# Hand-ordered prologue: first layer norm, PE warm-up transposes and the first weight chunks pinned into a fixed per-engine order

A Trainium2 kernel in Tile, reviewed for correctness before it was run.

## The reference

~~~python
import jax, jax.numpy as jnp
from jax import lax
import numpy as np
D_MODEL = 1024
BATCH = 1
SEQ = 512
DEPTH = 2
POOL_GROUPS = 4
POOL_GROUP_DIM = 64
POOL_WINDOWS = (2, 4, 8, 16)
D_POOL = POOL_GROUPS * POOL_GROUP_DIM
D_CONV = 256
CONV_WIDTH = 31
N_HEADS = 8
N_KV_HEADS = 2
HEAD_DIM = 64
D_ATTN = N_HEADS * HEAD_DIM
D_KV = N_KV_HEADS * HEAD_DIM
IDX_HEADS = 8
IDX_DIM = 64
TOPK_MAX = 256
Q_BLOCK = 128
ROPE_THETA = 10000.0
N_BRANCH = 3
IN_SIZES = (D_POOL, 2 * D_CONV, D_ATTN, D_KV, D_KV, IDX_HEADS * IDX_DIM, IDX_DIM, IDX_HEADS, N_BRANCH * D_MODEL)
D_IN = sum(IN_SIZES)
D_FF = 2816
FFN_CONV_WIDTH = 3
LN_EPS = 1e-5
DEEPNORM_ALPHA = (2 * DEPTH) ** 0.25
DEEPNORM_BETA = (8 * DEPTH) ** -0.25
kernel_name = "hybrid_pool_conformer_dsa_gated_deepnorm"
def layer_norm(x, g, b):
    xf = x.astype(jnp.float32)
    mu = jnp.mean(xf, axis=-1, keepdims=True)
    var = jnp.mean(jnp.square(xf - mu), axis=-1, keepdims=True)
    y = (xf - mu) * lax.rsqrt(var + LN_EPS) * g.astype(jnp.float32) + b.astype(jnp.float32)
    return y.astype(x.dtype)
def rope(x, positions):
    half = x.shape[-1] // 2
    inv_freq = ROPE_THETA ** (-jnp.arange(half, dtype=jnp.float32) / half)
    ang = positions.astype(jnp.float32)[..., None] * inv_freq
    cos = jnp.cos(ang)[:, :, None, :]
    sin = jnp.sin(ang)[:, :, None, :]
    xf = x.astype(jnp.float32)
    x1, x2 = xf[..., :half], xf[..., half:]
    return jnp.concatenate([x1 * cos - x2 * sin, x2 * cos + x1 * sin], axis=-1).astype(x.dtype)
def causal_dwconv(x, w, b):
    k, c = w.shape
    y = lax.conv_general_dilated(
        x, w[:, None, :].astype(x.dtype), window_strides=(1,), padding=[(k - 1, 0)],
        dimension_numbers=('NWC', 'WIO', 'NWC'), feature_group_count=c)
    return y + b
def split_cols(z, sizes):
    out, off = [], 0
    for s in sizes:
        out.append(z[..., off:off + s])
        off += s
    return out
def pool_mixer(u, pool_w, pool_scale):
    B, L, _ = u.shape
    uf = u.astype(jnp.float32).reshape(B, L, POOL_GROUPS, POOL_GROUP_DIM)
    cs0 = jnp.pad(jnp.cumsum(uf, axis=1), ((0, 0), (1, 0), (0, 0), (0, 0)))
    t = jnp.arange(L)
    pooled = []
    for g, win in enumerate(POOL_WINDOWS):
        start = jnp.maximum(t + 1 - win, 0)
        s = cs0[:, 1:, g] - cs0[:, start, g]
        cnt = (t + 1 - start).astype(jnp.float32)[None, :, None]
        pooled.append(s / cnt)
    mixed = jnp.stack(pooled, axis=2) - uf
    y = jnp.einsum('blgc,gcd->blgd', mixed, pool_w.astype(jnp.float32))
    return (y.reshape(B, L, D_POOL) * pool_scale.astype(jnp.float32)).astype(u.dtype)
def conformer_conv(u, dw_w, dw_b, ln_g, ln_b, w_pw):
    a, gate = jnp.split(u, 2, axis=-1)
    h = a * jax.nn.sigmoid(gate)
    h = causal_dwconv(h, dw_w, dw_b)
    h = jax.nn.silu(layer_norm(h, ln_g, ln_b))
    return h @ w_pw
def dsa_attention(q, k, v, q_idx, k_idx, w_idx):
    B, L = q.shape[0], q.shape[1]
    topk = min(TOPK_MAX, L // 4)
    n_blk = L // Q_BLOCK
    group = N_HEADS // N_KV_HEADS
    key_pos = jnp.arange(L)
    k_idx_f = k_idx.astype(jnp.float32)
    def block(i):
        q0 = i * Q_BLOCK
        qpos = q0 + jnp.arange(Q_BLOCK)
        qb = lax.dynamic_slice_in_dim(q, q0, Q_BLOCK, axis=1)
        qib = lax.dynamic_slice_in_dim(q_idx, q0, Q_BLOCK, axis=1).astype(jnp.float32)
        wib = lax.dynamic_slice_in_dim(w_idx, q0, Q_BLOCK, axis=1).astype(jnp.float32)
        logits = jnp.einsum('bqhd,bsd->bqsh', qib, k_idx_f)
        score = jnp.einsum('bqsh,bqh->bqs', jax.nn.relu(logits), wib)
        causal = key_pos[None, :] <= qpos[:, None]
        score = jnp.where(causal[None], score, -jnp.inf)
        _, idx = lax.top_k(score, topk)
        valid = idx <= qpos[None, :, None]
        k_sel = jax.vmap(lambda kk, ii: kk[ii])(k, idx)
        v_sel = jax.vmap(lambda vv, ii: vv[ii])(v, idx)
        qg = qb.reshape(B, Q_BLOCK, N_KV_HEADS, group, HEAD_DIM).astype(jnp.float32)
        s = jnp.einsum('bqngd,bqknd->bngqk', qg, k_sel.astype(jnp.float32)) * (HEAD_DIM ** -0.5)
        s = jnp.where(valid[:, None, None], s, -jnp.inf)
        p = jax.nn.softmax(s, axis=-1)
        o = jnp.einsum('bngqk,bqknd->bqngd', p, v_sel.astype(jnp.float32))
        return o.reshape(B, Q_BLOCK, D_ATTN).astype(q.dtype)
    out = lax.map(block, jnp.arange(n_blk))
    return out.transpose(1, 0, 2, 3).reshape(B, L, D_ATTN)
def token_mix(h, positions, w_in, b_in, pool_w, pool_scale, w_pool_out, conv_dw_w, conv_dw_b,
              conv_ln_g, conv_ln_b, w_conv_out, w_attn_out, w_o):
    B, L, _ = h.shape
    z = h @ w_in + b_in
    u_pool, u_conv, q, k, v, qi, ki, wi, gates = split_cols(z, IN_SIZES)
    q = rope(q.reshape(B, L, N_HEADS, HEAD_DIM), positions)
    k = rope(k.reshape(B, L, N_KV_HEADS, HEAD_DIM), positions)
    v = v.reshape(B, L, N_KV_HEADS, HEAD_DIM)
    qi = rope(qi.reshape(B, L, IDX_HEADS, IDX_DIM), positions) * (IDX_DIM ** -0.5)
    ki = rope(ki[:, :, None, :], positions)[:, :, 0, :]
    wi = wi * (IDX_HEADS ** -0.5)
    y_pool = pool_mixer(u_pool, pool_w, pool_scale) @ w_pool_out
    y_conv = conformer_conv(u_conv, conv_dw_w, conv_dw_b, conv_ln_g, conv_ln_b, w_conv_out)
    y_attn = dsa_attention(q, k, v, qi, ki, wi) @ w_attn_out
    g = jax.nn.sigmoid(gates.astype(jnp.float32)).reshape(B, L, N_BRANCH, D_MODEL).astype(h.dtype)
    merged = g[:, :, 0] * y_pool + g[:, :, 1] * y_conv + g[:, :, 2] * y_attn
    return merged @ w_o
def conv_ffn(h, w_up, ffn_dw_w, ffn_dw_b, w_down):
    u = causal_dwconv(h @ w_up, ffn_dw_w, ffn_dw_b)
    gate, val = jnp.split(u, 2, axis=-1)
    return (jax.nn.silu(gate) * val) @ w_down
def setup_inputs(seed: int = 0) -> dict:
    key = jax.random.key(seed)
    ks = jax.random.split(key, 24)
    f32 = jnp.float32
    def nrm(k, shape, scale):
        return jax.random.normal(k, shape, f32) * scale
    return {
        "x": nrm(ks[0], (BATCH, SEQ, D_MODEL), 1.0),
        "positions": jnp.broadcast_to(jnp.arange(SEQ, dtype=jnp.int32), (BATCH, SEQ)),
        "ln_in_g": 1.0 + nrm(ks[1], (D_MODEL,), 0.02),
        "ln_in_b": nrm(ks[2], (D_MODEL,), 0.02),
        "w_in": nrm(ks[3], (DEPTH, D_MODEL, D_IN), D_MODEL ** -0.5),
        "b_in": nrm(ks[4], (DEPTH, D_IN), 0.02),
        "pool_w": nrm(ks[5], (DEPTH, POOL_GROUPS, POOL_GROUP_DIM, POOL_GROUP_DIM), POOL_GROUP_DIM ** -0.5),
        "pool_scale": 1.0 + nrm(ks[6], (DEPTH, D_POOL), 0.1),
        "w_pool_out": nrm(ks[7], (DEPTH, D_POOL, D_MODEL), D_POOL ** -0.5),
        "conv_dw_w": nrm(ks[8], (DEPTH, CONV_WIDTH, D_CONV), CONV_WIDTH ** -0.5),
        "conv_dw_b": nrm(ks[9], (DEPTH, D_CONV), 0.02),
        "conv_ln_g": 1.0 + nrm(ks[10], (DEPTH, D_CONV), 0.02),
        "conv_ln_b": nrm(ks[11], (DEPTH, D_CONV), 0.02),
        "w_conv_out": nrm(ks[12], (DEPTH, D_CONV, D_MODEL), D_CONV ** -0.5),
        "w_attn_out": nrm(ks[13], (DEPTH, D_ATTN, D_MODEL), D_ATTN ** -0.5),
        "w_o": nrm(ks[14], (DEPTH, D_MODEL, D_MODEL), DEEPNORM_BETA * D_MODEL ** -0.5),
        "ln1_g": 1.0 + nrm(ks[15], (DEPTH, D_MODEL), 0.02),
        "ln1_b": nrm(ks[16], (DEPTH, D_MODEL), 0.02),
        "w_up": nrm(ks[17], (DEPTH, D_MODEL, 2 * D_FF), D_MODEL ** -0.5),
        "ffn_dw_w": nrm(ks[18], (DEPTH, FFN_CONV_WIDTH, 2 * D_FF), FFN_CONV_WIDTH ** -0.5),
        "ffn_dw_b": nrm(ks[19], (DEPTH, 2 * D_FF), 0.02),
        "w_down": nrm(ks[20], (DEPTH, D_FF, D_MODEL), DEEPNORM_BETA * D_FF ** -0.5),
        "ln2_g": 1.0 + nrm(ks[21], (DEPTH, D_MODEL), 0.02),
        "ln2_b": nrm(ks[22], (DEPTH, D_MODEL), 0.02),
    }
def reference(x, positions, ln_in_g, ln_in_b, w_in, b_in, pool_w, pool_scale, w_pool_out,
              conv_dw_w, conv_dw_b, conv_ln_g, conv_ln_b, w_conv_out, w_attn_out, w_o,
              ln1_g, ln1_b, w_up, ffn_dw_w, ffn_dw_b, w_down, ln2_g, ln2_b):
    h = layer_norm(x, ln_in_g, ln_in_b)
    for l in range(DEPTH):
        mix = token_mix(h, positions, w_in[l], b_in[l], pool_w[l], pool_scale[l], w_pool_out[l],
                        conv_dw_w[l], conv_dw_b[l], conv_ln_g[l], conv_ln_b[l], w_conv_out[l],
                        w_attn_out[l], w_o[l])
        h = layer_norm(DEEPNORM_ALPHA * h + mix, ln1_g[l], ln1_b[l])
        ffn = conv_ffn(h, w_up[l], ffn_dw_w[l], ffn_dw_b[l], w_down[l])
        h = layer_norm(DEEPNORM_ALPHA * h + ffn, ln2_g[l], ln2_b[l])
    return h
_drawn_inputs = setup_inputs
def setup_inputs(seed=0):
    import zlib
    import numpy as np
    out = dict(_drawn_inputs(seed))
    spreads = {}
    factors = {'b_in': 6.55,
     'conv_dw_b': 8.0,
     'conv_ln_g': 21.873,
     'conv_ln_b': 21.798,
     'ffn_dw_b': 6.624,
     'pool_scale': 3.387}
    for name, (base, spread) in spreads.items():
        noise = np.random.default_rng([zlib.crc32(name.encode()), seed]).standard_normal(out[name].shape)
        drawn = base * np.exp(spread * noise) if base else spread * noise
        out[name] = __import__('jax').numpy.asarray(drawn.astype(out[name].dtype))
    for name, factor in factors.items():
        out[name] = (out[name] * factor).astype(out[name].dtype)
    return out
~~~

## The kernel before

This version passed the check below.

Parts that the change does not touch are left out, as marked.

~~~python
from contextlib import ExitStack
import concourse.bass as bass
import concourse.tile as tile
from concourse import mybir
from concourse.masks import make_identity
from concourse._compat import with_exitstack
F32 = mybir.dt.float32
F32R = mybir.dt.float32r
I32 = mybir.dt.int32
AF = mybir.ActivationFunctionType
ALU = mybir.AluOpType
PSUM = bass.MemoryType.PSUM
P = 128
D = 1024
L = 512
NB = 4
KT = 8
DEPTH = 2
ALPHA = float((2 * DEPTH) ** 0.25)
EPS = 1e-5
NH = 8
WINS = (2, 4, 8, 16)
CW = 31
D_FF = 2816
NF = D_FF // P
TOPK = 128
FILL = -3.0e38
CFILL = -1.0e38
PO_B = 0
PO_PS = 41
PO_CW = 43
PO_CB = 105
PO_CG = 107
PO_CLB = 109
PO_FW = 111
PO_FB = 243
PO_LN = 287
NPAR = 367
N_CHUNK = 123
NSPLIT = {"mix": 3, "ffn": 3}
LAG = 2
MIX_SIDE = range(24, 42, 2)
ISSUE_ORDER = mybir.DependencyInfo(mybir.DependencyClass.NoSync, mybir.DependencyReason.DATA)
SIDE = 4
LN_POOL = ()
TAIL = 3
PI = 3.141592653589793
class Weights:
    def __init__(self, tc, w, raw_pool, split_pool, look, nchunk):
        self.tc, self.nc, self.w = tc, tc.nc, w
        self.raw_pool, self.split_pool = raw_pool, split_pool
        self.look = look
        self.n = nchunk
        self.emitted = 0
        self.used = 0
        self.ready = []
        self.side = set()
    def emit(self, upto):
        nc = self.nc
        while self.emitted < min(upto, self.n):
            raw = self.raw_pool.tile([P, D], F32, name="w_raw", tag="w_raw")
            nc.sync.dma_start(out=raw, in_=self.w[self.emitted])
            hi = self.split_pool.tile([P, D], F32R, name="w_hi", tag="w_hi")
            lo = self.split_pool.tile([P, D], F32R, name="w_lo", tag="w_lo")
            with self.tc.high_priority():
                nc.scalar.activation(hi, raw, AF.Copy)
                eng = nc.gpsimd if self.emitted in self.side else nc.vector
                for c in range(2 if self.emitted in self.side else 1):
                    cs = slice(512 * c, 512 * c + 512) if self.emitted in self.side else slice(0, D)
                    eng.tensor_tensor(out=lo[:, cs], in0=raw[:, cs], in1=hi[:, cs].bitcast(F32),
                                      op=ALU.subtract)
            self.ready.append((hi, lo))
            self.emitted += 1
    def take(self, look=None):
        self.emit(self.used + 1 + (self.look if look is None else look))
        self.used += 1
        return self.ready.pop(0)
@with_exitstack
def trunk_kernel(ctx, tc, x, positions, w, poolw, params, lnv, cons, out):
    nc = tc.nc
    V, A, G, T = nc.vector, nc.scalar, nc.gpsimd, nc.tensor
    const = ctx.enter_context(tc.tile_pool(name="const", bufs=1))
    ps = ctx.enter_context(tc.tile_pool(name="ps", bufs=1, space=PSUM))
    gb_pool = ctx.enter_context(tc.tile_pool(name="gb", bufs=4))
    raw_pool = ctx.enter_context(tc.tile_pool(name="wr", bufs=2))
    split_pool = ctx.enter_context(tc.tile_pool(name="wsp", bufs=4))
    sm = ctx.enter_context(tc.tile_pool(name="sm", bufs=4))
    W = Weights(tc, w, raw_pool, split_pool, 2, DEPTH * N_CHUNK)
    BANKS = {"a": 3, "s": 2, "p": 2, "v": 1}
    def bank(tag="a"):
        return ps.tile([P, 512], F32, name=f"pb_{tag}", tag=tag, bufs=BANKS[tag])
    def g_slot(dt=F32):
        return gb_pool.tile([P, L], dt, name="gbt", tag="gb")
    def split_lo(lo, src, hi, eng=None):
        (eng or V).tensor_tensor(out=lo, in0=src, in1=hi.bitcast(F32), op=ALU.subtract)
    h = const.tile([P, NB, D], F32, name="h")
    xv = x[0].rearrange("(b p) d -> p b d", p=P)
    par = const.tile([P, DEPTH, NPAR], F32, name="par")
    nc.scalar.dma_start(out=par[:, 0, PO_LN:NPAR], in_=params[:, 0, PO_LN:NPAR])
    for b in range(NB):
        nc.sync.dma_start(out=h[:, b, :], in_=xv[:, b, :])
    nc.sync.dma_start(out=par[:, 0, 0:PO_LN], in_=params[:, 0, 0:PO_LN])
    nc.sync.dma_start(out=par[:, 1, 0:PO_LN], in_=params[:, 1, 0:PO_LN])
    ident = const.tile([P, P], F32, name="ident")
    make_identity(nc, ident)
    cst = const.tile([P, 37], F32, name="cst")
    nc.scalar.dma_start(out=cst, in_=cons)
    half_par = const.tile([P, DEPTH, 45], F32, name="half_par")
    mhalf = const.tile([P, 1], F32, name="mhalf")
    V.memset(mhalf, -0.5)
    tri = const.tile([P, P], F32, name="tri")
    G.memset(tri, 0.0)
    G.affine_select(out=tri, in_=tri, pattern=[[-1, P]], compare_op=ALU.is_ge,
                    fill=FILL, base=0, channel_multiplier=1)
    ctri = const.tile([P, P], F32, name="ctri")
    G.memset(ctri, 0.0)
    G.affine_select(out=ctri, in_=ctri, pattern=[[-1, P]], compare_op=ALU.is_ge,
                    fill=CFILL, base=0, channel_multiplier=1)
    hT_hi = const.tile([P, KT, L], F32R, name="hT_hi")
    hT_lo = const.tile([P, KT, L], F32R, name="hT_lo")
    cosT = const.tile([P, L], F32, name="cosT")
    sinT = const.tile([P, L], F32, name="sinT")
    def load_gb(i, c, after=None):
        gb = []
        for v in range(2):
            t = g_slot()
            if after is not None:
                V.tensor_copy(t[:, 0:1], after)
            nc.scalar.dma_start(out=t, in_=lnv[i, v:v + 1, c * 512:(c + 1) * 512].to_broadcast([P, 512]))
            gb.append(t)
        return gb
    class Norm:
        def __init__(self, i, last=False):
            self.i, self.last = i, last
            self.gb = [load_gb(i, c) for c in range(2)] if last else None
            self.st = [None] * NB
            self.tr = [None] * NB
        def stats(self, b, c):
            if c == 0:
                self.st[b] = sm.tile([P, 2, 6], F32, name="ln_st")
            V.bn_stats(self.st[b][:, c, :], h[:, b, c * 512:(c + 1) * 512])
        def apply(self, b):
            mv = sm.tile([P, 2], F32, name="ln_mv")
            V.bn_aggr(mv, self.st[b])
            ve = sm.tile([P, 1], F32, name="ln_ve")
            V.tensor_scalar(ve, mv[:, 1:2], EPS, None, op0=ALU.add)
            rs = sm.tile([P, 1], F32, name="ln_rs")
            G.tensor_tensor(out=rs, in0=ve, in1=mhalf, op=ALU.pow)
            if self.last:
                for c in range(2):
                    lo = (256 if b == NB - 1 else 512) if c == 0 else 0
                    hb = h[:, b, c * 512:(c + 1) * 512]
                    if lo:
                        hp = hb[:, 0:lo]
                        V.tensor_scalar(hp, hp, mv[:, 0:1], rs, op0=ALU.subtract, op1=ALU.mult)
                        G.tensor_tensor(out=hp, in0=hp, in1=self.gb[c][0][:, 0:lo], op=ALU.mult)
                        G.tensor_tensor(out=hp, in0=hp, in1=self.gb[c][1][:, 0:lo], op=ALU.add)
                    if lo < 512:
                        hv = hb[:, lo:512]
                        V.scalar_tensor_tensor(out=hv, in0=hv, scalar=mv[:, 0:1], in1=self.gb[c][0][:, lo:512],
                                               op0=ALU.subtract, op1=ALU.mult)
                        V.scalar_tensor_tensor(out=hv, in0=hv, scalar=rs, in1=self.gb[c][1][:, lo:512],
                                               op0=ALU.mult, op1=ALU.add)
                    nc.sync.dma_start(out=out[0, b * P:(b + 1) * P, c * 512:(c + 1) * 512], in_=hb)
                return
            for half in range(2):
                hb = h[:, b, half * 512:(half + 1) * 512]
                V.tensor_scalar(hb, hb, mv[:, 0:1], rs, op0=ALU.subtract, op1=ALU.mult)
                pt = bank("a")
                for k in range(4):
                    self.tr[b] = T.transpose(pt[:, k * P:(k + 1) * P], hb[:, k * P:(k + 1) * P], ident)
                y = g_slot().rearrange("p (k t) -> p k t", k=4)
                for k in range(4):
                    p0 = PO_LN + self.i * 16 + half * 4 + k
                    if k == 3:
                        V.tensor_scalar(y[:, k, :], pt[:, k * P:(k + 1) * P], par[:, 0, p0:p0 + 1],
                                        par[:, 0, p0 + 8:p0 + 9], op0=ALU.mult, op1=ALU.add)
                        continue
                    A.activation(y[:, k, :], pt[:, k * P:(k + 1) * P], AF.Identity,
                                 bias=par[:, 0, p0 + 8:p0 + 9], scale=par[:, 0, p0:p0 + 1])
                hi = hT_hi[:, half * 4:half * 4 + 4, b * P:(b + 1) * P]
                lo = hT_lo[:, half * 4:half * 4 + 4, b * P:(b + 1) * P]
                A.activation(hi, y, AF.Copy)
                split_lo(lo, y, hi, G if half in LN_POOL else V)
        def residual(self, c):
            gb = load_gb(self.i, c, hT_lo[:, KT - 1, L - 1:L].bitcast(F32))
            def block(b, behind=None):
                hb = h[:, b, c * 512:(c + 1) * 512]
                m = G.tensor_tensor(out=hb, in0=hb, in1=gb[0], op=ALU.mult)
                if behind is not None:
                    tc.add_manual_dep(m.ins, behind.ins.name, ISSUE_ORDER)
                G.tensor_tensor(out=hb, in0=hb, in1=gb[1], op=ALU.add)
            return block
    class Head:
        def __init__(self, c0s):
            self.c0s = c0s
            self.wts = None
        def block(self, b):
            if self.wts is None:
                n = len(self.c0s)
                self.wts = [W.take(look=n - 1 - i) for i in range(n)]
                self.os = [bank(t) for t, _ in zip(("v", "s", "s"), self.c0s)]
            if b % 2 == 1:
                for o, wt, c0 in zip(self.os, self.wts, self.c0s):
                    in_part(o, wt, c0, max(c0, (b - 1) * P), (b + 1) * P)
    def setup():
        norm = Norm(0)
        for b in range(NB):
            for c in range(2):
                norm.stats(b, c)
            norm.apply(b)
            mix_head.block(b)
        V.tensor_scalar(half_par[:, :, 0:41], par[:, :, PO_B:PO_B + 41], 0.5, None, op0=ALU.mult)
        V.tensor_scalar(half_par[:, :, 41:45], par[:, :, PO_CG:PO_CG + 4], 0.5, None, op0=ALU.mult)
        with tc.tile_pool(name="rt", bufs=1) as rt:
            sel = rt.tile([P, NB, NB, 32], F32R, name="sel")
            G.tensor_copy(sel, ident.rearrange("p (b f) -> p b f", b=NB).unsqueeze(2).to_broadcast([P, NB, NB, 32]))
            pi = rt.tile([P, P], I32, name="pi")
            for b in range(NB):
                nc.sync.dma_start(out=pi[32 * b:32 * b + 32, :],
                                    in_=positions[:, b * P:(b + 1) * P].to_broadcast([32, P]))
            both = rt.tile([P, 2, P], F32, name="both")
            ang, cang = both[:, 0, :], both[:, 1, :]
            V.tensor_scalar(ang, pi, cst[:, 0:1], None, op0=ALU.mult)
            n = rt.tile([P, P], F32, name="n")
            magic = 12582912.0
            V.tensor_scalar(n, ang, 1.0 / (2 * PI), magic, op0=ALU.mult, op1=ALU.add)
            V.tensor_scalar(n, n, magic, None, op0=ALU.subtract)
            for c in (6.28125, 0.00193023681640625, 5.066394805908203e-06,
                      2 * PI - 6.28125 - 0.00193023681640625 - 5.066394805908203e-06):
                V.scalar_tensor_tensor(out=ang, in0=n, scalar=-c, in1=ang, op0=ALU.mult, op1=ALU.add)
            V.tensor_scalar(ang, ang, 3.1415925, -3.1415925, op0=ALU.min, op1=ALU.max)
            V.scalar_tensor_tensor(out=cang, in0=ang, scalar=-1.0, in1=ang, op0=ALU.mult, op1=ALU.min)
            V.tensor_scalar(cang, cang, PI / 2, None, op0=ALU.add)
            A.activation(both, both, AF.Sin)
            b_hi = rt.tile([P, 2, P], F32R, name="b_hi")
            b_lo = rt.tile([P, 2, P], F32R, name="b_lo")
            A.activation(b_hi, both, AF.Copy)
            split_lo(b_lo, both, b_hi)
            for half in range(2):
                o = bank("p").rearrange("p (b v t) -> p b v t", b=2, v=2)
                for b in range(2):
                    w = sel[:, 2 * half + b].rearrange("p r f -> p (r f)")
                    T.matmul(o[:, b], w, b_hi, start=True, stop=False)
                    T.matmul(o[:, b], w, b_lo, start=False, stop=True)
                ts = slice(2 * half * P, 2 * half * P + 2 * P)
                A.activation(sinT[:, ts].rearrange("p (b t) -> p b t", b=2), o[:, :, 0], AF.Copy, scale=cst[:, 1:2])
                V.tensor_copy(cosT[:, ts].rearrange("p (b t) -> p b t", b=2), o[:, :, 1])
        return norm
    def proj(o, wt, col, xs, kts, behind=None):
        hi, lo = wt
        xh, xl = xs
        n = len(kts)
        for i, (wc, xc) in enumerate(kts):
            wh = hi[:, col + wc:col + wc + P]
            wl = lo[:, col + wc:col + wc + P]
            mm = T.matmul(o, wh, xh(xc), start=(i == 0), stop=False)
            if behind is not None and i == 4:
                tc.add_manual_dep(mm.ins, behind.ins.name, ISSUE_ORDER)
            T.matmul(o, wh, xl(xc), start=False, stop=False)
            T.matmul(o, wl, xh(xc), start=False, stop=(i == n - 1))
    def in_part(o, wt, c0, a, b, behind=None):
        proj(o[:, a - c0:b - c0], wt, 0,
             (lambda k: hT_hi[:, k, a:b], lambda k: hT_lo[:, k, a:b]),
             [(k * P, k) for k in range(KT)], behind)
    def in_tile(c0=0, tag="a", behind=None):
        wt = W.take()
        o = bank(tag)
        in_part(o, wt, c0, c0, L, behind)
        return o
    def down_proj(nk, lhs, ln, head):
        lh, ll = lhs
        norm = Norm(*ln)
        npair = nk // 2
        for s in range(2):
            po = [bank(t) for t in (("a", "a", "a", "v"), ("s", "s", "p", "p"))[s]]
            def mm(b, wt, kp, a):
                k = 2 * kp + a
                wh = wt[0][:, a * 512:(a + 1) * 512]
                wl = wt[1][:, a * 512:(a + 1) * 512]
                first = T.matmul(po[b], lh(k, b), wh, start=(k == 0), stop=False)
                T.matmul(po[b], lh(k, b), wl, start=False, stop=False)
                T.matmul(po[b], ll(k, b), wh, start=False, stop=(k == nk - 1))
                return first
            def finish(b):
                hv = h[:, b, s * 512:(s + 1) * 512]
                V.scalar_tensor_tensor(out=hv, in0=hv, scalar=ALPHA, in1=po[b],
                                       op0=ALU.mult, op1=ALU.add)
                norm.stats(b, s)
                if s == 1:
                    norm.apply(b)
            nt = TAIL if s == 1 else 0
            if nt:
                W.side.update(range(W.used + npair - 1, W.used + npair + SIDE))
            for kp in range(npair - nt):
                wt = W.take()
                for a in range(2):
                    for b in range(NB):
                        mm(b, wt, kp, a)
                        if s == 0 and kp == npair - 1 and a == 1:
                            finish(b)
            if nt:
                wts = [W.take(look=nt - 1 - i) for i in range(nt)]
                W.emit(W.used + 4 - nt)
                for b in range(NB):
                    for i in range(nt):
                        for a in range(2):
                            first = mm(b, wts[i], npair - nt + i, a)
                            if i == a == 0 and b >= LAG and norm.tr[b - LAG] is not None:
                                tc.add_manual_dep(first.ins, norm.tr[b - LAG].ins.name, ISSUE_ORDER)
                    finish(b)
        if head is not None:
            for b in range(NB):
                head.block(b)
        return norm
    def mix(l, head, prev, ln, nxt):
        es = ExitStack()
        with es:
            mp = es.enter_context(tc.tile_pool(name=f"mix{l}", bufs=1))
            def slot(tag, bufs, dt=F32, shape=None, name=None):
                return mp.tile(shape or [P, L], dt, name=name or tag, tag=tag, bufs=bufs)
            def q_slot(tag, dt=F32R):
                return slot(tag, {"qa": 6, "qb": 4, "qc": 4}[tag], dt)
            def t_slot(dt=F32):
                return slot("t", 4, dt)
            def u_slot(dt=F32):
                return slot("u", 3, dt)
            def p_slot(dt=F32):
                return slot("part", 9, dt, [P, 528])
            def c_slot(dt=F32):
                return slot("cv", 4, dt, [P, 544])
            def pb(ct):
                return par[:, l, PO_B + ct:PO_B + ct + 1]
            def hb(ct):
                return half_par[:, l, ct:ct + 1]
            bga, bgb = [], []
            W.side.update(l * N_CHUNK + i for i in MIX_SIDE)
            def pump(q, n):
                while q and n > 0:
# ... lines 340 to 348 left out
            def swapped(t, c0, slot_s):
                n = L - c0
                sw = slot_s()
                for r in range(4):
                    nc.sync.dma_start(out=sw[32 * r:32 * r + 32, 0:n],
                                      in_=t[32 * (r ^ 1):32 * (r ^ 1) + 32, 0:n])
                G.tensor_tensor(out=sw[:, 0:n], in0=sw[:, 0:n], in1=sinT[:, c0:L], op=ALU.mult)
                return sw[:, 0:n]
            def rotate(o, bias, c0, slot_s):
                n = L - c0
                t = t_slot()
                A.activation(t[:, 0:n], o[:, 0:n], AF.Identity, bias=bias)
                V.scalar_tensor_tensor(out=o[:, 0:n], in0=o[:, 0:n], scalar=bias, in1=cosT[:, c0:L],
                                       op0=ALU.add, op1=ALU.mult)
                sw = swapped(t, c0, slot_s)
                V.tensor_tensor(out=o[:, 0:n], in0=o[:, 0:n], in1=sw, op=ALU.add)
                return o[:, 0:n]
            UP, DN = slice(0, 64), slice(64, 128)
            def stack(a, s0, s1):
                for s, r, q in ((s0, UP, DN), (s1, DN, UP)):
                    A.activation(s[r], a[r], AF.Copy)
                    split_lo(s[q], a[r], s[r])
                return s0, s1
            o = head.os[0]
            t = t_slot()
            A.activation(t[0:64], o[0:64], AF.Identity, bias=pb(0)[0:64])
            A.activation(t[64:128], o[0:64], AF.Identity, bias=pb(0)[0:64])
            wis = t_slot()[0:8]
            A.activation(wis, o[64:72], AF.Identity, bias=pb(0)[64:72])
            a = p_slot()[:, 0:L]
            V.tensor_tensor(out=a, in0=t, in1=cosT, op=ALU.mult)
# ... lines 380 to 406 left out
            def index_gen(i):
# ... lines 408 to 427 left out
                for _ in range(TOPK // 8):
                    m8 = sm.tile([P, 8], F32, name="m8")
# ... lines 430 to 510 left out
            def conv_gen():
# ... lines 512 to 536 left out
                for bp in range(2):
# ... lines 538 to 544 left out
                    for bb in range(2):
                        seg = pt[:, bb * 256:(bb + 1) * 256]
                        st = sm.tile([P, 6], F32, name="c_st")
                        V.bn_stats(st, seg)
                        mv = sm.tile([P, 2], F32, name="ln_mv")
                        V.bn_aggr(mv, st)
                        ve = sm.tile([P, 1], F32, name="ln_ve")
                        V.tensor_scalar(ve, mv[:, 1:2], EPS, None, op0=ALU.add)
                        rs = sm.tile([P, 1], F32, name="ln_rs")
# ... lines 554 to 595 left out
            def attn_gen(i):
# ... lines 597 to 599 left out
                for g in range(2):
                    rows, other = (UP, DN) if g == 0 else (DN, UP)
                    pes = []
                    for j in range(4):
# ... lines 604 to 607 left out
                        mx = sm.tile([P, 1], F32, name="mx")
                        V.tensor_tensor_reduce(out=pe[:, 0:wd], in0=s[:, 0:wd], in1=masks[i], scale=-0.125,
                                               scalar=3.0e38, op0=ALU.add, op1=ALU.min, accum_out=mx)
                        rsum = sm.tile([P, 1], F32, name="rsum")
                        A.activation(pe[:, 0:wd], pe[:, 0:wd], AF.Exp, bias=mx, scale=-1.0, accum_out=rsum)
                        rin = sm.tile([P, 1], F32, name="rin")
                        V.reciprocal(rin, rsum)
                        V.tensor_scalar(pe[:, 0:wd], pe[:, 0:wd], rin, None, op0=ALU.mult)
                        pes.append(pe)
                        yield wd * 0.00104 + 0.2
                    pv = bank("v")
                    for kt in range(i + 1):
                        pt = bank("p")
                        for j in range(4):
                            T.transpose(pt[:, j * P:(j + 1) * P], pes[j][:, kt * P:(kt + 1) * P], ident)
                        phi, plo = q_slot("qb"), q_slot("qb")
                        A.activation(phi, pt, AF.Copy)
                        split_lo(plo, pt, phi)
                        T.matmul(pv, v_st[:, g, kt, :], phi, start=(kt == 0), stop=False)
                        last_pv[0] = T.matmul(pv, v_st[:, g, kt, :], plo, start=False, stop=(kt == i))
                        yield 0.6
                    A.activation(cross[rows], pv[other], AF.Copy)
                    V.tensor_tensor(out=osum[rows], in0=cross[rows], in1=pv[rows], op=ALU.add)
                    yield 1.2
                ov = osum.rearrange("p (j t) -> p j t", j=4)
                A.activation(qa_hi[:, :, qc], ov, AF.Copy)
                split_lo(qa_lo[:, :, qc], ov, qa_hi[:, :, qc])
            bga.extend(attn_gen(i) for i in range(NB))
            partial = [None] * KT
            def gate_term(ct, y):
                o = in_tile()
                th = t_slot()
                A.activation(th, o, AF.Tanh, bias=hb(ct), scale=0.5)
                return th
            def y_small(wt, jj, src):
                o = bank("a")
                proj(o, wt, jj * 256, (lambda k: src[k][0], lambda k: src[k][1]), [(0, 0), (P, 1)])
                return o
            for jt in range(KT):
                if jt % 4 == 0:
                    wt = W.take()
                th = gate_term(17 + jt, None)
                y = y_small(wt, jt % 4, pool_out)
                partial[jt] = p_slot()[:, 0:L]
                V.scalar_tensor_tensor(out=partial[jt], in0=th, scalar=1.0, in1=y, op0=ALU.add, op1=ALU.mult)
                step(3.0, 7)
                if jt % 2 == 0:
                    query(jt // 2)
            gts = [None] * KT
            def late_gate(jt, th):
                o = in_tile(behind=last_pv[0] if jt == KT - 1 else None)
                A.activation(th, o, AF.Tanh, bias=hb(33 + jt), scale=0.5)
                gts[jt] = th
            for jt in range(4):
                late_gate(jt, g_slot())
                step(5.0, 4)
            drain(bgb)
            for jt in range(KT):
                if jt % 4 == 0:
                    wt = W.take()
                th = gate_term(25 + jt, None)
                y = y_small(wt, jt % 4, conv_out)
                tm = t_slot()
                V.scalar_tensor_tensor(out=tm, in0=th, scalar=1.0, in1=y, op0=ALU.add, op1=ALU.mult)
                G.tensor_tensor(out=partial[jt], in0=partial[jt], in1=tm, op=ALU.add)
                step(7.0, 0)
            drain(bga)
            for jt in range(4, KT):
                late_gate(jt, c_slot()[:, 0:L])
            merged = []
            for jt in range(KT):
                if jt % 2 == 0:
                    wt = W.take()
                y = bank("a")
                proj(y, wt, (jt % 2) * 512, (lambda k: qa_hi[:, k, :], lambda k: qa_lo[:, k, :]),
                     [(k * P, k) for k in range(4)])
                tm = t_slot()
# ... lines 685 to 688 left out
                elif 2 <= jt <= 5:
                    res(jt - 2, add)
                hi, lo = q_slot("qa" if jt < 6 else "qb"), p_slot(F32R)[:, 0:L]
                A.activation(hi, partial[jt], AF.Copy, scale=0.5)
                V.scalar_tensor_tensor(out=lo, in0=partial[jt], scalar=0.5, in1=hi.bitcast(F32),
                                       op0=ALU.mult, op1=ALU.subtract)
                merged.append((hi, lo))
            res = prev.residual(1)
            for b in range(NB):
                res(b, add)
            return down_proj(KT, (lambda k, b: merged[k][0][:, b * P:(b + 1) * P],
                           lambda k, b: merged[k][1][:, b * P:(b + 1) * P]), ln, nxt)
    def ffn(l, head, prev, ln, nxt):
        with tc.tile_pool(name=f"ffn{l}", bufs=1) as fp:
            g_hi = fp.tile([P, NF, L], F32R, name="g_hi")
            g_lo = fp.tile([P, NF, L], F32R, name="g_lo")
            for f in range(NF):
                ys = []
                for z in range(2):
                    i = 2 * f + z
                    o = head.os[i] if i < len(head.os) else in_tile()
                    t = fp.tile([P, L], F32, name="fu", tag="fu", bufs=4)
                    ct = z * NF + f
                    def tapw(i):
                        k = PO_FW + ct * 3 + i
                        return par[:, l, k:k + 1]
                    A.activation(t, o, AF.Identity, bias=par[:, l, PO_FB + ct:PO_FB + ct + 1], scale=tapw(2))
                    V.scalar_tensor_tensor(out=t[:, 1:L], in0=o[:, 0:L - 1], scalar=tapw(1),
                                           in1=t[:, 1:L], op0=ALU.mult, op1=ALU.add)
                    V.scalar_tensor_tensor(out=t[:, 2:L], in0=o[:, 0:L - 2], scalar=tapw(0),
                                           in1=t[:, 2:L], op0=ALU.mult, op1=ALU.add)
                    ys.append(t)
                if f == 2:
                    for c in range(2):
                        res = prev.residual(c)
                        for b in range(NB):
                            res(b)
                A.activation(ys[0], ys[0], AF.Silu)
                G.tensor_tensor(out=ys[1], in0=ys[0], in1=ys[1], op=ALU.mult)
                A.activation(g_hi[:, f, :], ys[1], AF.Copy)
                split_lo(g_lo[:, f, :], ys[1], g_hi[:, f, :])
            return down_proj(NF, (lambda k, b: g_hi[:, k, b * P:(b + 1) * P],
                           lambda k, b: g_lo[:, k, b * P:(b + 1) * P]), ln, nxt)
    def new_head(kind):
        return Head((0,) * NSPLIT[kind])
    W.side.update(range(2))
    mix_head = new_head("mix")
    norm = setup()
    for l in range(DEPTH):
        ffn_head = new_head("ffn")
        norm = mix(l, mix_head, norm, (1 + 2 * l, False), ffn_head)
        last = l == DEPTH - 1
        mix_head = None if last else new_head("mix")
        norm = ffn(l, ffn_head, norm, (2 + 2 * l, last), mix_head)
def _chunks(a, np):
    c0 = {"pool": 0, "ca": 256, "cg": 512, "q": 768, "k": 1280, "v": 1408, "qi": 1536, "ki": 2048,
          "wi": 2112, "g": 2120}
    cols = [np.concatenate([np.arange(c0["ki"], c0["ki"] + 64), np.arange(c0["wi"], c0["wi"] + 8),
                            np.full(56, -1)])]
    cols.append(c0["k"] + np.arange(128))
    for j in range(4):
        cols.append(c0["qi"] + 128 * j + np.arange(128))
    for name in ("pool", "cg", "ca"):
        for j in range(2):
            cols.append(c0[name] + 128 * j + np.arange(128))
    cols.append(c0["v"] + np.arange(128))
    for j in range(4):
        cols.append(np.concatenate([c0["q"] + 64 * j + np.arange(64), c0["q"] + 64 * (4 + j) + np.arange(64)]))
    for j in range(24):
        cols.append(c0["g"] + 128 * j + np.arange(128))
    cols = np.stack(cols)
    w = np.empty((DEPTH, N_CHUNK, P, D), np.float32)
    par = np.zeros((P, DEPTH, NPAR), np.float32)
    for l in range(DEPTH):
        win = np.concatenate([a["w_in"][l], np.zeros((D, 1), np.float32)], axis=1)
        bin_ = np.concatenate([a["b_in"][l], np.zeros((1,), np.float32)])
        tiles = win[:, cols].reshape(KT, P, 41, P).transpose(2, 1, 0, 3).reshape(41, P, D)
        par[:, l, PO_B:PO_B + 41] = bin_[cols].T
        small = []
        for name in ("w_pool_out", "w_conv_out"):
            small.append(a[name][l].reshape(2, P, 2, 4, P).transpose(2, 1, 3, 0, 4).reshape(2, P, D))
        wa = a["w_attn_out"][l].reshape(2, 4, 64, D).transpose(1, 0, 2, 3).reshape(4, P, 4, 2, P)
        wa = wa.transpose(2, 1, 3, 0, 4).reshape(4, P, D)
        seq = [tiles[i] for i in (0, 1, 6, 2, 3, 4, 5) + tuple(range(7, 13))]
        for br in range(2):
            for hh in range(2):
                seq.append(small[br][hh])
                for j in range(4):
                    seq.append(tiles[17 + br * 8 + hh * 4 + j])
                    if br == 0 and j % 2 == 0:
                        seq.append(tiles[13 + 2 * hh + j // 2])
            seq.extend(tiles[33 + br * 4:37 + br * 4])
        seq.extend(wa)
        wo = a["w_o"][l].reshape(4, 2, P, 2, 512).transpose(3, 0, 2, 1, 4).reshape(8, P, D)
        seq.extend(wo)
        up = a["w_up"][l].reshape(KT, P, 2, NF, P).transpose(3, 2, 1, 0, 4).reshape(2 * NF, P, D)
        seq.extend(up)
        wd = a["w_down"][l].reshape(NF // 2, 2, P, 2, 512).transpose(3, 0, 2, 1, 4).reshape(NF, P, D)
        seq.extend(wd)
        assert len(seq) == N_CHUNK
        for i, s in enumerate(seq):
            w[l, i] = s
        par[:, l, PO_PS:PO_PS + 2] = a["pool_scale"][l].reshape(2, P).T
        par[:, l, PO_CW:PO_CW + 62] = a["conv_dw_w"][l].reshape(CW, 2, P).transpose(2, 1, 0).reshape(P, 62)
        par[:, l, PO_CB:PO_CB + 2] = a["conv_dw_b"][l].reshape(2, P).T
        par[:, l, PO_CG:PO_CG + 2] = a["conv_ln_g"][l].reshape(2, P).T
        par[:, l, PO_CLB:PO_CLB + 2] = a["conv_ln_b"][l].reshape(2, P).T
        par[:, l, PO_FW:PO_FW + 132] = a["ffn_dw_w"][l].reshape(3, 2 * NF, P).transpose(2, 1, 0).reshape(P, 132)
        par[:, l, PO_FB:PO_FB + 44] = a["ffn_dw_b"][l].reshape(2 * NF, P).T
    poolw = np.zeros((DEPTH, P, 2, P), np.float32)
    for g in range(4):
        r = slice(64 * (g % 2), 64 * (g % 2) + 64)
        poolw[:, r, g // 2, r] = a["pool_w"][:, g]
    lnv = np.stack([np.stack([a["ln_in_g"], a["ln_in_b"]])] +
                   [np.stack([a[f"ln{i}_g"][l], a[f"ln{i}_b"][l]]) for l in range(DEPTH) for i in (1, 2)])
    par[:, 0, PO_LN:PO_LN + 80] = lnv.reshape(10 * KT, P).T
    cons = np.zeros((P, 37), np.float32)
    p = np.arange(P)
    cons[:, 0] = (10000.0 ** (-(p % 32) / 32.0)).astype(np.float32)
    cons[:, 1] = np.where(p % 64 < 32, -1.0, 1.0)
    for c in range(2):
        win = np.where(p < 64, WINS[2 * c], WINS[2 * c + 1])
        cons[:, 2 + c] = 1.0 / win
        cons[:, 5 + 16 * c:21 + 16 * c] = 1.0 / np.minimum(np.arange(1, 17)[None, :], win[:, None])
    return (w.reshape(DEPTH * N_CHUNK, P, D), poolw.reshape(DEPTH, P, 2 * P), par, np.ascontiguousarray(lnv), cons)
_OUTS = [((1, L, D), "float32")]
def kernel(**inputs):
# ... lines 816 to 819 left out
    a = {k: np.asarray(v) for k, v in inputs.items()}
    w, poolw, par, lnv, cons = _chunks(a, np)
    arrs = {"x": a["x"], "positions": a["positions"], "w": w, "poolw": poolw, "params": par, "lnv": lnv,
            "cons": cons}
    nc = _bacc.Bacc("TRN2", target_bir_lowering=False, num_devices=1)
    arrays, args = {}, []
    for name, v in arrs.items():
        v = np.ascontiguousarray(v)
        arrays[f"in_{name}_dram"] = v
        args.append(nc.dram_tensor(f"in_{name}_dram", v.shape, mybir.dt.from_np(v.dtype), kind="ExternalInput").ap())
    for i, (shape, dtype) in enumerate(_OUTS):
        dt = mybir.dt.from_np(np.dtype(dtype))
        args.append(nc.dram_tensor(f"out_{i}_dram", shape, dt, kind="ExternalOutput").ap())
    with _tile.TileContext(nc, schedule_with_timeline_sim=True) as tc:
        trunk_kernel(tc, *args)
    r = _run(nc, [arrays], core_ids=[0])
    return r.results[0]["out_0_dram"]
~~~

## The change

The prologue is rewritten so that the four blocks of the input layer norm, the hi/lo split of the first four weight chunks and the first three projection tiles interleave in a hand-chosen order on each engine. A `pin` helper chains instructions of one engine with NoSync edges. Dummy transposes of `ident` into a spare PSUM bank keep TensorE busy while the first data arrives. The first x block is loaded in two halves and weight chunk 0 is requested earlier, so that the first statistics and matmuls can start sooner.

~~~diff
--- before.py
+++ after.py
@@ -54,22 +54,23 @@
         self.emitted = 0
         self.used = 0
         self.ready = []
         self.side = set()
+        self.hi = self.lo = None
     def emit(self, upto):
         nc = self.nc
         while self.emitted < min(upto, self.n):
             raw = self.raw_pool.tile([P, D], F32, name="w_raw", tag="w_raw")
             nc.sync.dma_start(out=raw, in_=self.w[self.emitted])
             hi = self.split_pool.tile([P, D], F32R, name="w_hi", tag="w_hi")
             lo = self.split_pool.tile([P, D], F32R, name="w_lo", tag="w_lo")
             with self.tc.high_priority():
-                nc.scalar.activation(hi, raw, AF.Copy)
+                self.hi = nc.scalar.activation(hi, raw, AF.Copy)
                 eng = nc.gpsimd if self.emitted in self.side else nc.vector
                 for c in range(2 if self.emitted in self.side else 1):
                     cs = slice(512 * c, 512 * c + 512) if self.emitted in self.side else slice(0, D)
-                    eng.tensor_tensor(out=lo[:, cs], in0=raw[:, cs], in1=hi[:, cs].bitcast(F32),
-                                      op=ALU.subtract)
+                    self.lo = eng.tensor_tensor(out=lo[:, cs], in0=raw[:, cs], in1=hi[:, cs].bitcast(F32),
+                                                op=ALU.subtract)
             self.ready.append((hi, lo))
             self.emitted += 1
     def take(self, look=None):
         self.emit(self.used + 1 + (self.look if look is None else look))
@@ -96,9 +97,13 @@
     h = const.tile([P, NB, D], F32, name="h")
     xv = x[0].rearrange("(b p) d -> p b d", p=P)
     par = const.tile([P, DEPTH, NPAR], F32, name="par")
     nc.scalar.dma_start(out=par[:, 0, PO_LN:NPAR], in_=params[:, 0, PO_LN:NPAR])
-    for b in range(NB):
+    for c in range(2):
+        nc.sync.dma_start(out=h[:, 0, c * 512:(c + 1) * 512], in_=xv[:, 0, c * 512:(c + 1) * 512])
+    nc.sync.dma_start(out=h[:, 1, :], in_=xv[:, 1, :])
+    W.emit(1)
+    for b in range(2, NB):
         nc.sync.dma_start(out=h[:, b, :], in_=xv[:, b, :])
     nc.sync.dma_start(out=par[:, 0, 0:PO_LN], in_=params[:, 0, 0:PO_LN])
     nc.sync.dma_start(out=par[:, 1, 0:PO_LN], in_=params[:, 1, 0:PO_LN])
     ident = const.tile([P, P], F32, name="ident")
@@ -204,15 +209,135 @@
                 for o, wt, c0 in zip(self.os, self.wts, self.c0s):
                     in_part(o, wt, c0, max(c0, (b - 1) * P), (b + 1) * P)
     def setup():
         norm = Norm(0)
-        for b in range(NB):
-            for c in range(2):
-                norm.stats(b, c)
-            norm.apply(b)
-            mix_head.block(b)
-        V.tensor_scalar(half_par[:, :, 0:41], par[:, :, PO_B:PO_B + 41], 0.5, None, op0=ALU.mult)
-        V.tensor_scalar(half_par[:, :, 41:45], par[:, :, PO_CG:PO_CG + 4], 0.5, None, op0=ALU.mult)
+        last = {}
+        def pin(eng, ins):
+            if eng in last:
+                tc.add_manual_dep(ins.ins, last[eng].ins.name, ISSUE_ORDER)
+            last[eng] = ins
+            return ins
+        st, mv, rs, pts = {}, {}, {}, {}
+        idle = bank("p")
+        def fill(n):
+            for i in range(n):
+                pin(T, T.transpose(idle[:, (i % 4) * P:(i % 4 + 1) * P], ident, ident))
+        def stats(b, c):
+            if c == 0:
+                st[b] = sm.tile([P, 2, 6], F32, name="ln_st")
+            pin(V, V.bn_stats(st[b][:, c, :], h[:, b, c * 512:(c + 1) * 512]))
+        def scale(b):
+            mv[b] = sm.tile([P, 2], F32, name="ln_mv")
+            pin(V, V.bn_aggr(mv[b], st[b]))
+            ve = sm.tile([P, 1], F32, name="ln_ve")
+            pin(V, V.tensor_scalar(ve, mv[b][:, 1:2], EPS, None, op0=ALU.add))
+            rs[b] = sm.tile([P, 1], F32, name="ln_rs")
+            pin(G, G.tensor_tensor(out=rs[b], in0=ve, in1=mhalf, op=ALU.pow))
+        def center(b, c):
+            hb = h[:, b, c * 512:(c + 1) * 512]
+            pin(V, V.tensor_scalar(hb, hb, mv[b][:, 0:1], rs[b], op0=ALU.subtract, op1=ALU.mult))
+            pts[b, c] = bank("a")
+            for k in range(4):
+                pin(T, T.transpose(pts[b, c][:, k * P:(k + 1) * P], hb[:, k * P:(k + 1) * P], ident))
+        ysl = {}
+        def affine(b, c, ks, eng):
+            if (b, c) not in ysl:
+                ysl[b, c] = g_slot().rearrange("p (k t) -> p k t", k=4)
+            for k in ks:
+                p0 = PO_LN + c * 4 + k
+                src, sc, bi = pts[b, c][:, k * P:(k + 1) * P], par[:, 0, p0:p0 + 1], par[:, 0, p0 + 8:p0 + 9]
+                if eng is V:
+                    pin(V, V.tensor_scalar(ysl[b, c][:, k, :], src, sc, bi, op0=ALU.mult, op1=ALU.add))
+                else:
+                    pin(A, A.activation(ysl[b, c][:, k, :], src, AF.Identity, bias=bi, scale=sc))
+        def high(b, c):
+            pin(A, A.activation(hT_hi[:, c * 4:c * 4 + 4, b * P:(b + 1) * P], ysl[b, c], AF.Copy))
+        def low(b, c):
+            hi = hT_hi[:, c * 4:c * 4 + 4, b * P:(b + 1) * P]
+            pin(V, V.tensor_tensor(out=hT_lo[:, c * 4:c * 4 + 4, b * P:(b + 1) * P], in0=ysl[b, c],
+                                   in1=hi.bitcast(F32), op=ALU.subtract))
+        def weight(n):
+            W.emit(n)
+            pin(A, W.hi)
+            return W.lo
+        def tile(i, b):
+            o, (hi, lo) = mix_head.os[i], mix_head.wts[i]
+            ts = slice((b - 1) * P, (b + 1) * P)
+            n = 0
+            for wt, xt in ((hi, hT_hi), (hi, hT_lo), (lo, hT_hi)):
+                for k in range(KT):
+                    mm = T.matmul(o[:, ts], wt[:, k * P:(k + 1) * P], xt[:, k, ts],
+                                  start=(n == 0), stop=(n == 3 * KT - 1))
+                    if n in (0, 3 * KT - 1):
+                        pin(T, mm)
+                    n += 1
+        def block(b, c, eng):
+            affine(b, c, range(4), eng)
+        fill(34)
+        stats(0, 0)
+        stats(0, 1)
+        scale(0)
+        center(0, 0)
+        center(0, 1)
+        stats(1, 0)
+        stats(1, 1)
+        scale(1)
+        block(0, 0, A)
+        high(0, 0)
+        pin(A, W.hi)
+        first_lo = W.lo
+        fill(22)
+        block(0, 1, V)
+        high(0, 1)
+        center(1, 0)
+        center(1, 1)
+        low(0, 0)
+        low(0, 1)
+        block(1, 0, A)
+        high(1, 0)
+        block(1, 1, V)
+        low(1, 0)
+        pin(V, first_lo)
+        high(1, 1)
+        low(1, 1)
+        fill(22)
+        lo = weight(2)
+        mix_head.wts = [W.take(look=0) for _ in range(2)]
+        mix_head.os = [bank(t) for t in ("v", "s", "s")]
+        tile(0, 1)
+        stats(2, 0)
+        stats(2, 1)
+        scale(2)
+        pin(V, lo)
+        center(2, 0)
+        center(2, 1)
+        tile(1, 1)
+        stats(3, 0)
+        stats(3, 1)
+        scale(3)
+        lo = weight(3)
+        mix_head.wts.append(W.take(look=0))
+        block(2, 0, A)
+        high(2, 0)
+        block(2, 1, A)
+        high(2, 1)
+        pin(V, lo)
+        center(3, 0)
+        center(3, 1)
+        tile(2, 1)
+        block(3, 0, A)
+        block(3, 1, V)
+        low(2, 0)
+        low(2, 1)
+        high(3, 0)
+        high(3, 1)
+        low(3, 0)
+        low(3, 1)
+        lo = weight(4)
+        for i in range(2):
+            tile(i, 3)
+        pin(V, V.tensor_scalar(half_par[:, :, 0:41], par[:, :, PO_B:PO_B + 41], 0.5, None, op0=ALU.mult))
+        pin(V, V.tensor_scalar(half_par[:, :, 41:45], par[:, :, PO_CG:PO_CG + 4], 0.5, None, op0=ALU.mult))
         with tc.tile_pool(name="rt", bufs=1) as rt:
             sel = rt.tile([P, NB, NB, 32], F32R, name="sel")
             G.tensor_copy(sel, ident.rearrange("p (b f) -> p b f", b=NB).unsqueeze(2).to_broadcast([P, NB, NB, 32]))
             pi = rt.tile([P, P], I32, name="pi")
@@ -220,33 +345,35 @@
                 nc.sync.dma_start(out=pi[32 * b:32 * b + 32, :],
                                     in_=positions[:, b * P:(b + 1) * P].to_broadcast([32, P]))
             both = rt.tile([P, 2, P], F32, name="both")
             ang, cang = both[:, 0, :], both[:, 1, :]
-            V.tensor_scalar(ang, pi, cst[:, 0:1], None, op0=ALU.mult)
+            pin(V, V.tensor_scalar(ang, pi, cst[:, 0:1], None, op0=ALU.mult))
             n = rt.tile([P, P], F32, name="n")
             magic = 12582912.0
-            V.tensor_scalar(n, ang, 1.0 / (2 * PI), magic, op0=ALU.mult, op1=ALU.add)
-            V.tensor_scalar(n, n, magic, None, op0=ALU.subtract)
+            pin(V, V.tensor_scalar(n, ang, 1.0 / (2 * PI), magic, op0=ALU.mult, op1=ALU.add))
+            pin(V, V.tensor_scalar(n, n, magic, None, op0=ALU.subtract))
             for c in (6.28125, 0.00193023681640625, 5.066394805908203e-06,
                       2 * PI - 6.28125 - 0.00193023681640625 - 5.066394805908203e-06):
-                V.scalar_tensor_tensor(out=ang, in0=n, scalar=-c, in1=ang, op0=ALU.mult, op1=ALU.add)
-            V.tensor_scalar(ang, ang, 3.1415925, -3.1415925, op0=ALU.min, op1=ALU.max)
-            V.scalar_tensor_tensor(out=cang, in0=ang, scalar=-1.0, in1=ang, op0=ALU.mult, op1=ALU.min)
-            V.tensor_scalar(cang, cang, PI / 2, None, op0=ALU.add)
-            A.activation(both, both, AF.Sin)
+                pin(V, V.scalar_tensor_tensor(out=ang, in0=n, scalar=-c, in1=ang, op0=ALU.mult, op1=ALU.add))
+            pin(V, V.tensor_scalar(ang, ang, 3.1415925, -3.1415925, op0=ALU.min, op1=ALU.max))
+            pin(V, V.scalar_tensor_tensor(out=cang, in0=ang, scalar=-1.0, in1=ang, op0=ALU.mult, op1=ALU.min))
+            pin(V, V.tensor_scalar(cang, cang, PI / 2, None, op0=ALU.add))
+            pin(A, A.activation(both, both, AF.Sin))
             b_hi = rt.tile([P, 2, P], F32R, name="b_hi")
             b_lo = rt.tile([P, 2, P], F32R, name="b_lo")
-            A.activation(b_hi, both, AF.Copy)
-            split_lo(b_lo, both, b_hi)
+            pin(A, A.activation(b_hi, both, AF.Copy))
+            pin(V, lo)
+            pin(V, V.tensor_tensor(out=b_lo, in0=both, in1=b_hi.bitcast(F32), op=ALU.subtract))
             for half in range(2):
                 o = bank("p").rearrange("p (b v t) -> p b v t", b=2, v=2)
                 for b in range(2):
                     w = sel[:, 2 * half + b].rearrange("p r f -> p (r f)")
-                    T.matmul(o[:, b], w, b_hi, start=True, stop=False)
-                    T.matmul(o[:, b], w, b_lo, start=False, stop=True)
+                    pin(T, T.matmul(o[:, b], w, b_hi, start=True, stop=False))
+                    pin(T, T.matmul(o[:, b], w, b_lo, start=False, stop=True))
                 ts = slice(2 * half * P, 2 * half * P + 2 * P)
                 A.activation(sinT[:, ts].rearrange("p (b t) -> p b t", b=2), o[:, :, 0], AF.Copy, scale=cst[:, 1:2])
                 V.tensor_copy(cosT[:, ts].rearrange("p (b t) -> p b t", b=2), o[:, :, 1])
+            tile(2, 3)
         return norm
     def proj(o, wt, col, xs, kts, behind=None):
         hi, lo = wt
         xh, xl = xs
@@ -730,9 +857,8 @@
             return down_proj(NF, (lambda k, b: g_hi[:, k, b * P:(b + 1) * P],
                            lambda k, b: g_lo[:, k, b * P:(b + 1) * P]), ln, nxt)
     def new_head(kind):
         return Head((0,) * NSPLIT[kind])
-    W.side.update(range(2))
     mix_head = new_head("mix")
     norm = setup()
     for l in range(DEPTH):
         ffn_head = new_head("ffn")
~~~

## The check

The check is the build for the chip, then a run in the instruction-level simulator with its race detector on. The run must end, and the outputs must be finite and agree with the reference within bounds. The ways it can end:

A. it passes
B. a data race: two accesses to the same memory (SBUF, PSUM or DRAM) that nothing orders, a PSUM bank conflict among them
C. a semaphore race: a wait that different increments can meet, or an increment or clear that is not ordered with a wait and can change what the wait sees
D. deadlock or hang: instructions wait on each other for ever, whether the build finds the cycle, the simulator stops, or the run times out
E. NaN or inf turns up in an output or on the way
F. wrong values: finite, but they differ from the reference by more than the check allows
G. a read of memory that was never written or still holds another tile's data, or an access out of bounds
H. the build refuses the kernel: no space, an operand or instruction that the hardware rules do not allow, or a check of the builder such as low-precision accumulation
I. the chip stops the program with an error

## The review, before the run

**Pinned order against data order (highest risk).** Five instructions are pinned behind work traced after them: chunk 0's `W.hi`, `first_lo`, and the `lo` of chunks 1, 2 and 3. A cycle would need that later work to depend on them.
- ACT up to `W.hi` is `block(0, 0, A)` and `high(0, 0)`, which use no weight.
- `first_lo` sits after `low(1, 0)`. Its first consumer, `tile(0, 1)`, is later on PE, and nothing on DVE before it waits for that tile.
- Chunk 1's `lo` follows `scale(2)` and precedes `center(2, 0)`. `tile(1, 1)` follows the transposes of `center(2, 1)`.
- Chunk 2's `lo` follows `scale(3)`. `hi(2)` precedes `block(2, 0, A)` and needs only the raw DMA.
- Chunk 3's `hi` precedes Sin, and its `lo` precedes `b_lo`.

No cycle. `weight(n)` would pin a stale instruction if `emit` did nothing, but the emitted count goes 1, 2, 3, 4 and `take(look=0)` never runs ahead.

**Slots.**
- `w_raw` has 2 slots. Chunk 2 needs chunk 0's `hi` and `first_lo`; chunk 3 needs chunk 1's `hi` and `lo`. All of these precede the use.
- `w_hi`/`w_lo` have 4 slots each for exactly 4 chunks. Chunk 4 waits for `tile(0, 3)`.
- `gb` has 4 slots for 8 `ysl` tiles. Tiles 5 to 8 need `low(0,0)` through `low(1,1)`, all earlier on DVE. `block(3, 1, V)` precedes `low(2, 0)` but does not need its slot.
- Bank tag `a` has 3 slots for 8 `pts`. (1,1) waits for `block(0, 0, A)`, (2,0) for `block(0, 1, V)`, (2,1) for `block(1, 0, A)`, (3,0) for `block(1, 1, V)`, (3,1) for `block(2, 0, A)`. Each is earlier on its engine.
- Tag `p`: `idle` and two rope banks share 2 slots. The last fill is long before the second rope bank.
- `ln_st`, `ln_mv`, `ln_ve`, `ln_rs`: four tiles each in four slots.

**PSUM accumulation.** `tile(i, b)` pins only matmuls 0 and 23. The middle ones write the same columns, so they stay ordered. Its halves are columns 0:256 and 256:512 of one bank, and the first group is finished before the second starts. The Trainium skill's PSUM page says a starting matmul clears bits of the whole bank but leaves data, so the first half survives. `idle` is written only by PE and never read.

**Same-engine data dependence.** Many pinned pairs also carry a real read-after-write: `bn_stats` to `bn_aggr`, `affine` to `high`, the `ang` chain. The skill's VectorE page says such pairs need a semaphore. A NoSync edge that replaced the tracked edge would be a race. The edge is recorded in addition to access tracking, so it should not displace it. No earlier use in the shown code clearly combines the two.

**Indices and values.** `p0 = PO_LN + c * 4 + k` with bias at `p0 + 8` matches the old formula for norm 0. The three product terms are unchanged; only their order differs (all hi·hi, then hi·lo, then lo·hi). That moves rounding slightly, and a top-k near-tie could flip, but the old version had the same exposure. `norm` is still returned, and `residual` uses only its `i`. Head weights are chunks 0, 1, 2, and the next `take` gives chunk 3 as before.

**Uninitialised reads.** `ident` and `mhalf` are complete before use through ordinary tracking, as are `cst` and `par`. Both halves of x block 0 are loaded. All three head banks are fully written by `tile(·, 1)` and `tile(·, 3)`.

**Names.** The local `tile`, `last` and `n` shadow outer names without harm. Pool calls go through attributes.

**Least trust:** `pin(A, W.hi)` and `pin(V, first_lo)`, where an earlier-traced instruction is made to follow a later-traced one. The order is acyclic, so a scheduler that draws edges before sorting can honour it.

Chances: A 79%, B 4%, C 1%, D 7%, E 1%, F 4%, G 1%, H 3%, I 0%.

Forecast: A.

## The result

The version passed the check. It also gave the right result on a Trainium2 chip.

## Which parts matter

Each of these was run through the same check:

- the change without its part at lines 244 to 245 (from `T.matmul(o[:, b], w, b_hi, start=True, stop=False)`) of the kernel before: passed the check

## Why

The most exposed part is the chain built by `pin`, because it adds order edges on top of the data order. An edge that ran against the data would close a cycle. Four `pin` calls place an instruction behind work traced after it: `pin(A, W.hi)` and `pin(V, first_lo)` for chunk 0, and `pin(V, lo)` for chunks 1 and 3.

- Chunk 0's `hi` follows `high(0, 0)` on ScalarE, and nothing up to there reads a weight.
- `first_lo` follows `low(1, 0)`. Its first reader, `tile(0, 1)`, comes later.
- Chunk 1's `lo` follows `scale(2)`, and `tile(1, 1)` comes after `center(2, 1)`.
- Chunk 3's `lo` follows the angle chain, and no head tile uses chunk 3.

Swapping `pin(V, lo)` for chunk 1 to a place behind something fed by `tile(1, 1)` would have closed a loop. That is read from the code and not run.

The chain takes `W.lo` to be a VectorE instruction. `W.side.update(range(2))` is removed, so chunk 1 splits on `nc.vector` in one instruction, as chunk 0 does, which `W.emit(1)` emits while `W.side` is still empty. `MIX_SIDE = range(24, 42, 2)` does not reach chunks 2 and 3. Had the removed line stayed, `pin(V, lo)` for chunk 1 would have chained a GpSimd instruction into VectorE's list, and `W.lo` would have named only the second of two halves. What that does is not run.

The slots fit. The prologue splits exactly four chunks into `wsp` with `bufs=4`. `raw_pool` has two slots, so chunk 2 waits for chunk 0's `hi` and `lo`, and chunk 3 waits for chunk 1's. Both pairs stand earlier in the chains. Eight `ysl` tiles share four `gb` slots. The eighth, in `block(3, 1, V)`, needs the fourth tile's last reader, `low(1, 1)`, which is earlier on VectorE. With `low(1, 1)` moved behind `block(3, 1, V)`, the write would have waited for a reader pinned behind it; not run. Eight `pts` banks share three `a` banks. The eighth needs the fifth to be read, by `block(2, 0, A)`, which ScalarE reaches without it.

The head's PSUM use keeps the old shape. Each bank is filled in halves, columns 0:256 and then 256:512, as the old `in_part` calls did, and the old version passed. The pins on matmuls 0 and 23, with the order that the shared columns give the matmuls between them, put the whole first group ahead of the second. A second `start` while the first group was open could have turned adds into overwrites. In these sums only the order of the products changed. The affine step also moved some tiles between ScalarE and VectorE, which may round differently. The values stayed in bounds.

`idle` is written by `fill` and never read, so its contents cannot reach the output. Its two-bank tag still serves both rope banks.

Many pinned pairs also carry real data, such as `bn_stats` into `bn_aggr`. The race detector was on and reported nothing, so the added edges did not remove the tracked order in a way it could see.

The run with the rope matmuls unpinned also passed. So those pins are not needed to pass the check; their effect on time is not shown. No run leaves out any one of the other pins, the early `W.emit(1)` or the fills alone.

## On a chip

This version also gave the right result on a Trainium2 chip. The Trainium skill's page "VectorE: DVE Perf Modes" reports a `[P,1]` statistic read stale there when no semaphore stands between two consecutive VectorE instructions. The right result shows no sign of that here, but it does not show that each such pair waits. How many chip runs were made, and with which inputs, is not shown.

## The review in hindsight

The forecast was right. The deciding step was tracing each late pin against the reader of the pinned value, together with the slot counts for `w_raw`, `gb` and the `a` banks. Together they argue against a deadlock from lines of code.

One statement is wrong: "Five instructions are pinned behind work traced after them". Chunk 2's `lo` is pinned behind `scale(3)`, which is traced before `lo = weight(3)`, so there are four. The conclusion does not change.

A check is missing. The review took it for granted that `W.lo` is a VectorE instruction. That rests on the removed `W.side.update(range(2))` and on the range of `MIX_SIDE`, and it deserved a line.

The point about a NoSync edge displacing a tracked one was left as "should not". The check then answered it for this kernel, without showing how the builder treats such a pair.

## What to carry to other kernels

When a change adds order edges by hand, list the chain of each engine and, for every instruction pinned late, find its readers and check that nothing ahead of it in the chain waits, directly or through another engine, for any of them. Then count slots along the same chains: a tile that needs a slot must come after the last reader or writer of the tile that holds it. Hand order on one engine does not replace the wait that a same-engine read-after-write needs, so check that the data dependence is still tracked. A pin whose removal still passes, as with the rope matmuls here, is not by itself what makes the check pass.
